# Schedule of the seven-product column groups of the down projection in the second feed-forward pass, and the first store of their DRAM sums

A Trainium2 kernel in Tile, reviewed for correctness before it was run.

## The reference

~~~python
import math
import jax, jax.numpy as jnp
from jax import lax
import numpy as np
D_MODEL = 2048
BATCH = 1
SEQ = 256
DEPTH = 2
HEAD_DIM = 128
MIX_WIDTH = D_MODEL
ATTN_HEADS = (MIX_WIDTH // 2) // HEAD_DIM
ATTN_WIDTH = ATTN_HEADS * HEAD_DIM
GMLP_WIDTH = MIX_WIDTH - ATTN_WIDTH
GMLP_GROUPS = 8
GMLP_GROUP_DIM = GMLP_WIDTH // GMLP_GROUPS
CHUNK = 128
DILATED_BRANCHES = ((128, 1), (512, 4), (2048, 16))
ROPE_THETA = 10000.0
D_FF = 4 * D_MODEL
NORM_EPS = 1e-6
LN_EPS = 1e-5
IN_WIDTH = 3 * ATTN_WIDTH + 2 * GMLP_WIDTH
kernel_name = "hybrid_dilated_attn_gmlp_trunk"
def rms_norm(x, g):
    xf = x.astype(jnp.float32)
    y = xf * lax.rsqrt(jnp.mean(xf * xf, axis=-1, keepdims=True) + NORM_EPS)
    return (y * g.astype(jnp.float32)).astype(x.dtype)
def layer_norm(x, g, b):
    xf = x.astype(jnp.float32)
    mu = jnp.mean(xf, axis=-1, keepdims=True)
    xc = xf - mu
    var = jnp.mean(xc * xc, axis=-1, keepdims=True)
    y = xc * lax.rsqrt(var + LN_EPS) * g.astype(jnp.float32) + b.astype(jnp.float32)
    return y.astype(x.dtype)
def rotary(x, pos):
    half = HEAD_DIM // 2
    inv_freq = ROPE_THETA ** (-jnp.arange(half, dtype=jnp.float32) / half)
    ang = pos.astype(jnp.float32)[:, None] * inv_freq[None, :]
    cos = jnp.cos(ang)[None, :, None, :]
    sin = jnp.sin(ang)[None, :, None, :]
    xf = x.astype(jnp.float32)
    x1, x2 = xf[..., :half], xf[..., half:]
    return jnp.concatenate([x1 * cos - x2 * sin, x2 * cos + x1 * sin], axis=-1).astype(x.dtype)
def dilated_branch(q, k, v, window, dilation):
    B, S, H, Dh = q.shape
    blk = window // dilation
    span = dilation * blk
    s_pad = -(-S // span) * span
    nb = s_pad // span
    pad = ((0, 0), (0, s_pad - S), (0, 0), (0, 0))
    def blocks(t):
        return jnp.pad(t, pad).reshape(B, nb, blk, dilation, H, Dh)
    def with_prev(t):
        prev = jnp.concatenate([jnp.zeros_like(t[:, :1]), t[:, :-1]], axis=1)
        return jnp.concatenate([prev, t], axis=2)
    qb = blocks(q)
    kc = with_prev(blocks(k))
    vc = with_prev(blocks(v))
    scores = jnp.einsum('bnqrhd,bnkrhd->bnrhqk', qb, kc,
                        preferred_element_type=jnp.float32) * (Dh ** -0.5)
    qi = jnp.arange(blk)[:, None]
    kj = jnp.arange(2 * blk)[None, :]
    dist = qi - kj + blk
    key_idx = jnp.arange(nb)[:, None, None] * blk - blk + kj[None]
    valid = (dist >= 0)[None] & (dist <= blk)[None] & (key_idx >= 0)
    scores = jnp.where(valid[None, :, None, None], scores, -jnp.inf)
    m = jnp.max(scores, axis=-1, keepdims=True)
    p = jnp.exp(scores - m)
    l = jnp.sum(p, axis=-1, keepdims=True)
    o = jnp.einsum('bnrhqk,bnkrhd->bnqrhd', p / l, vc.astype(jnp.float32))
    lse = jnp.transpose((m + jnp.log(l))[..., 0], (0, 1, 4, 2, 3))
    o = o.reshape(B, s_pad, H, Dh)[:, :S]
    lse = lse.reshape(B, s_pad, H)[:, :S]
    return o, lse
def dilated_attention(q, k, v):
    outs, lses = [], []
    for window, dilation in DILATED_BRANCHES:
        o, lse = dilated_branch(q, k, v, window, dilation)
        outs.append(o)
        lses.append(lse)
    w = jax.nn.softmax(jnp.stack(lses, axis=0), axis=0)
    return jnp.einsum('nbsh,nbshd->bshd', w, jnp.stack(outs, axis=0))
def chunked_gmlp(u, v, ln_g, ln_b, w_s, b_s):
    B, S, _ = u.shape
    nc = S // CHUNK
    v = layer_norm(v.reshape(B, S, GMLP_GROUPS, GMLP_GROUP_DIM), ln_g, ln_b)
    v = v.reshape(B, nc, CHUNK, GMLP_GROUPS, GMLP_GROUP_DIM)
    causal = jnp.tril(jnp.ones((CHUNK, CHUNK), dtype=w_s.dtype))
    sp = jnp.einsum('gts,bcsgd->bctgd', w_s * causal[None], v) \
        + jnp.transpose(b_s)[None, None, :, :, None]
    out = u.reshape(B, nc, CHUNK, GMLP_GROUPS, GMLP_GROUP_DIM) * sp
    return out.reshape(B, S, GMLP_WIDTH)
def setup_inputs(seed: int = 0) -> dict:
    key = jax.random.key(seed)
    ks = jax.random.split(key, 13)
    f32 = jnp.float32
    nrm = lambda k, shape, s: jax.random.normal(k, shape, f32) * s
    return {
        "x": nrm(ks[0], (BATCH, SEQ, D_MODEL), 1.0),
        "norm1_g": 1.0 + nrm(ks[1], (DEPTH, D_MODEL), 0.02),
        "w_in": nrm(ks[2], (DEPTH, D_MODEL, IN_WIDTH), D_MODEL ** -0.5),
        "gmlp_ln_g": 1.0 + nrm(ks[3], (DEPTH, GMLP_GROUPS, GMLP_GROUP_DIM), 0.02),
        "gmlp_ln_b": nrm(ks[4], (DEPTH, GMLP_GROUPS, GMLP_GROUP_DIM), 0.02),
        "w_spatial": nrm(ks[5], (DEPTH, GMLP_GROUPS, CHUNK, CHUNK), CHUNK ** -0.5),
        "b_spatial": 1.0 + nrm(ks[6], (DEPTH, GMLP_GROUPS, CHUNK), 0.1),
        "w_out": nrm(ks[7], (DEPTH, MIX_WIDTH, D_MODEL), MIX_WIDTH ** -0.5),
        "norm2_g": 1.0 + nrm(ks[8], (DEPTH, D_MODEL), 0.02),
        "w_up": nrm(ks[9], (DEPTH, D_MODEL, D_FF), D_MODEL ** -0.5),
        "w_down": nrm(ks[10], (DEPTH, D_FF, D_MODEL), D_FF ** -0.5),
        "final_g": 1.0 + nrm(ks[11], (D_MODEL,), 0.02),
    }
def reference(x, norm1_g, w_in, gmlp_ln_g, gmlp_ln_b, w_spatial, b_spatial,
              w_out, norm2_g, w_up, w_down, final_g):
    B, S, _ = x.shape
    pos = jnp.arange(S, dtype=jnp.int32)
    splits = [ATTN_WIDTH, 2 * ATTN_WIDTH, 3 * ATTN_WIDTH, 3 * ATTN_WIDTH + GMLP_WIDTH]
    for l in range(DEPTH):
        h = rms_norm(x, norm1_g[l])
        z = h @ w_in[l]
        q, k, v, gu, gv = jnp.split(z, splits, axis=-1)
        heads = (B, S, ATTN_HEADS, HEAD_DIM)
        q = rotary(q.reshape(heads), pos)
        k = rotary(k.reshape(heads), pos)
        attn = dilated_attention(q, k, v.reshape(heads)).reshape(B, S, ATTN_WIDTH)
        gm = chunked_gmlp(jax.nn.gelu(gu), jax.nn.gelu(gv), gmlp_ln_g[l], gmlp_ln_b[l],
                          w_spatial[l], b_spatial[l])
        mix = jnp.concatenate([attn.astype(x.dtype), gm.astype(x.dtype)], axis=-1)
        x = x + mix @ w_out[l]
        h2 = rms_norm(x, norm2_g[l])
        x = x + jnp.square(jax.nn.relu(h2 @ w_up[l])) @ w_down[l]
    return rms_norm(x, final_g)
_drawn_inputs = setup_inputs
def setup_inputs(seed=0):
    import zlib
    import numpy as np
    out = dict(_drawn_inputs(seed))
    spreads = {}
    factors = {'norm1_g': 3.218, 'gmlp_ln_g': 7.991, 'gmlp_ln_b': 8.0, 'final_g': 8.41, 'norm2_g': 8.0}
    for name, (base, spread) in spreads.items():
        noise = np.random.default_rng([zlib.crc32(name.encode()), seed]).standard_normal(out[name].shape)
        drawn = base * np.exp(spread * noise) if base else spread * noise
        out[name] = __import__('jax').numpy.asarray(drawn.astype(out[name].dtype))
    for name, factor in factors.items():
        out[name] = (out[name] * factor).astype(out[name].dtype)
    return out
~~~

## The kernel before

This version passed the check below.

Parts that the change does not touch are left out, as marked.

~~~python
import math
from contextlib import ExitStack
import concourse.bass as bass
import concourse.tile as tile
from concourse import mybir
from concourse._compat import with_exitstack
F32 = mybir.dt.float32
F32R = mybir.dt.float32r
I32 = mybir.dt.int32
AF = mybir.ActivationFunctionType
OP = mybir.AluOpType
AX = mybir.AxisListType
P = 128
D = 2048
S = 256
DEPTH = 2
KC = D // P
NH = 8
AW = NH * P
INW = 5 * AW
DFF = 4 * D
NORM_EPS = 1e-6
LN_EPS = 1e-5
SCALE = P ** -0.5
GC0 = math.sqrt(2.0 / math.pi)
GC1 = GC0 * 0.044715
MAGIC = float(0x5F3759DF)
BRANCHES = ((128, 1), (512, 4), (2048, 16))
NEG = -1.0e30
RAW_BUFS = 7
HI_BUFS = 6
LO_BUFS = 6
FRONT = ("cosR", "nr", "rv2", "rt2", "nhalf", "mx", "den")
BUDGET = 1.2
ORDER = {1: ((7, 10), (13, 14)), 6: ((12, 15), (2, 3), (7, 8)), 7: ((7, 10), (2, 3)), 8: ()}
FINAL = (7, 7, 6)
LAST = (4, 6, 8, 10, 0, 2, 12, 14)
USUAL = ((7, 9), (2, 3), (13, 14))
WARM = 11
HALVES = 5
BEHIND, BETWEEN = 3, 2
D_SCORES, D_NORM, D_TURN, D_VALUES = 2, 1, 3, 2
def constants():
    import numpy as np
    half = P // 2
    inv = (10000.0 ** (-np.arange(half, dtype=np.float64) / half)).astype(np.float32)
    ang = (np.arange(S, dtype=np.float32)[:, None] * inv[None, :]).astype(np.float64)
    cos, sin = np.cos(ang).T, np.sin(ang).T
    cos = np.concatenate([cos, cos], 0)
    sin = np.concatenate([-sin, sin], 0)
    d = P + np.arange(P)[:, None] - np.arange(2 * P)[None, :]
    n = np.zeros(d.shape)
    for window, dilation in BRANCHES:
        n += (d >= 0) & (d <= window) & (d % dilation == 0)
    mask = np.where(n > 0, np.log(np.maximum(n, 1)), NEG)
    tri = np.triu(np.ones((P, P)))
    return np.concatenate([cos, sin, mask, tri, np.eye(P)], 1).astype(np.float32)
@with_exitstack
def trunk(ctx: ExitStack, tc: tile.TileContext, layout, xT, consts, gains, w, b_sp, w_sp, out):
    nc = tc.nc
    ctx.enter_context(tc.manual_schedule())
    cp = ctx.enter_context(tc.tile_pool(name="cp", bufs=1))
    wp = ctx.enter_context(tc.tile_pool(name="wp", bufs=1))
    fp = ctx.enter_context(tc.tile_pool(name="fp", bufs=1))
    hp = ctx.enter_context(tc.tile_pool(name="hp", bufs=1))
    tp = ctx.enter_context(tc.tile_pool(name="tp", bufs=1))
    dp = ctx.enter_context(tc.tile_pool(name="dp", bufs=1, space=bass.MemoryType.DRAM))
    pacc = ctx.enter_context(tc.tile_pool(name="pacc", bufs=1, space=bass.MemoryType.PSUM))
    paux = ctx.enter_context(tc.tile_pool(name="paux", bufs=4, space=bass.MemoryType.PSUM))
    vec, act, pe = nc.vector, nc.scalar, nc.tensor
    ARENA = {}
    for tag, size, copies in (("spb", 1024, 1), ("wsp", 1024, 1), ("vt", 2048, 1), ("k", 512, 2), ("tmpA", 1024, 1),
                              ("q", 512, 1), ("p1", 512, 1), ("p0", 256, 1), ("pt", 384, 2), ("tmpB", 1024, 1)):
        ARENA[tag] = [sum(a[1] * a[2] for a in ARENA.values()), size, copies, 0]
    FIRST = 4096
    shared = [None]
    ar = tp.tile([P, sum(a[1] * a[2] for a in ARENA.values()) - FIRST], F32, name="ar")
    inner_flat = ar[:, 0:2048]
    inner = inner_flat.rearrange("p (k t) -> p k t", k=NH)
    stage, stage_one = ar[:, 2048:3840], ar[:, 3840:4096]
    rest_sums = ar[:, 4096:5120].rearrange("p (k t) -> p k t", k=4)
    def new_shared(dtype):
        shared[0] = tp.tile([P, FIRST], dtype, name="shared", tag="shared", bufs=1)
    def t32(name, shape, bufs=1, tag=None):
        if (tag or name) in ARENA:
            a = ARENA[tag or name]
            o = a[0] + a[3] % a[2] * a[1]
            a[3] += 1
            t = shared[0][:, o:o + math.prod(shape)] if o < FIRST else ar[:, o - FIRST:o - FIRST + math.prod(shape)]
            return t if len(shape) == 1 else t.rearrange("p (a b) -> p a b", a=shape[0])
        pool = fp if (tag or name) in FRONT else tp
        return pool.tile([P, *shape], F32, name=name, tag=tag or name, bufs=bufs)
    bank_at = [0]
    def acc_bank(i=None, of=4):
        if i is None:
            i = bank_at[0] = (bank_at[0] + 1) % of
        return pacc.tile([P, 512], F32, name=f"acc{i}", tag=f"acc{i}")
    def aux_bank():
        return paux.tile([P, 512], F32, name="aux", tag="aux")
    class Sub:
        loads, frees = True, 1
        def __init__(self, *spec):
            self.i = len(layout)
            self.kc, self.n = spec[-2:]
            layout.append(spec)
        def load(self, parts):
            self.raw = wp.tile([P, 1024], F32, name="raw", tag="raw", bufs=RAW_BUFS)
            m = 1024 // parts
            for j in range(parts):
                nc.sync.dma_start(self.raw[:, j * m:(j + 1) * m], w[self.i][:, j * m:(j + 1) * m])
        def high(self, parts, between=None):
            self.h = wp.tile([P, 1024], F32R, name="hi", tag="hi", bufs=HI_BUFS)
            self.hi = self.h.rearrange("p (k n) -> p k n", n=self.n)
            m = 1024 // parts
            for j in range(parts):
                if between and j:
                    between()
                act.activation(self.h[:, j * m:(j + 1) * m], self.raw[:, j * m:(j + 1) * m], AF.Copy)
        def low(self, parts, between=None):
            lo = wp.tile([P, 1024], F32R, name="lo", tag="lo", bufs=LO_BUFS)
            self.lo = lo.rearrange("p (k n) -> p k n", n=self.n)
            m = 1024 // parts
            for j in range(parts):
                r = slice(j * m, (j + 1) * m)
                if between and j:
                    between()
                vec.tensor_tensor(lo[:, r], self.raw[:, r], self.h[:, r].bitcast(F32), op=OP.subtract)
    class Top(Sub):
        def high(self, parts):
            h = wp.tile([P, 1024], F32R, name="hi", tag="hi", bufs=HI_BUFS)
            self.hi = h[:, 0:512].rearrange("p (k n) -> p k n", k=2)
            act.activation(self.hi, self.left(), AF.Copy)
        def low(self, parts):
            lo = wp.tile([P, 1024], F32R, name="lo", tag="lo", bufs=LO_BUFS)
            self.lo = lo[:, 0:512].rearrange("p (k n) -> p k n", k=2)
            vec.tensor_tensor(self.lo, self.left(), self.hi.bitcast(F32), op=OP.subtract)
        def left(self):
            return self.raw.rearrange("p (k n) -> p k n", k=2)[:, :, 0:256]
        def right(self):
            return self.raw.rearrange("p (k n) -> p k n", k=2)[:, :, 256:512]
        frees = 0
    class Bottom(Sub):
        left, right, frees = Top.left, Top.right, 0
    class Sums(Sub):
        loads = False
        def __init__(self, top, bottom, second):
            self.top, self.bottom, self.second = top, bottom, second
            self.n = 512
        def high(self, parts):
            t, b = self.top, self.bottom
            self.raw = (b if self.second else t).raw
            if not self.second:
                vec.tensor_tensor(t.left(), t.right(), t.left(), op=OP.subtract)
                vec.tensor_tensor(t.right(), b.right(), t.right(), op=OP.subtract)
            Sub.high(self, 1)
            if not self.second:
                vec.tensor_tensor(b.right(), b.right(), t.left(), op=OP.subtract)
                vec.tensor_tensor(b.left(), b.right(), b.left(), op=OP.subtract)
    con = cp.tile([P, 1024], F32, name="con")
    cols = cp.tile([P, (2 * DEPTH + 1) * KC + 2 * DEPTH * NH], F32, name="cols")
    g_all = cols[:, 0:(2 * DEPTH + 1) * KC].rearrange("p (a b) -> p a b", b=KC)
    lnb = cols[:, (2 * DEPTH + 1) * KC:].rearrange("p (a b c) -> p a b c", a=DEPTH, b=2)
    cos, sin = con[:, 0:256], con[:, 256:512]
    mask, tri, ident = con[:, 512:768], con[:, 768:896], con[:, 896:1024]
    ones = cp.tile([P, P], F32, name="ones")
    x = cp.tile([P, KC, S], F32, name="x")
    hs = hp.tile([P, KC, 2, S], F32R, name="hs")
    warm = cp.tile([P, 2], F32, name="warm")
    queue, due, behind = [], [], []
    now = [0]
    def later(delay, cost, fn):
        queue.append((now[0] + delay, cost, fn))
    def soon(delay, fn):
        due.append((now[0] + delay, fn))
    def run_due(calls=due):
        for item in [i for i in calls if i[0] <= now[0]]:
            calls.remove(item)
            item[1]()
    def run_queue(budget):
        while queue and queue[0][0] <= now[0] and budget > 0:
            _, cost, fn = queue.pop(0)
            budget -= cost
            fn()
    def run_until(done):
        while not done():
            queue.pop(0)[2]()
    def flush():
        for calls in (due, behind):
            while calls:
                calls.pop(0)[1]()
        run_until(lambda: not queue)
    class Norm:
        def __init__(self, g):
            self.g = g
            self.acc = []
            self.folded = False
        def chunks(self, c):
            self.chunks_high(c)
            self.chunks_low(c)
        def chunks_high(self, c, n=2):
            for j in range(c, c + n):
                act.activation(hs[:, j, 0, :], x[:, j, :], AF.Copy, scale=g_all[:, self.g, j:j + 1])
        def chunks_low(self, c, n=2):
            for j in range(c, c + n):
                vec.scalar_tensor_tensor(hs[:, j, 1, :], x[:, j, :], g_all[:, self.g, j:j + 1],
                                         hs[:, j, 0, :].bitcast(F32), op0=OP.mult, op1=OP.subtract)
        def square(self, c, alone=False):
# ... lines 208 to 215 left out
            else:
                vec.tensor_tensor(self.acc[0], self.acc[0], sq, op=OP.add)
        def gain(self, c):
            for j in range(c, c + 2):
                act.activation(x[:, j, :], x[:, j, :], AF.Copy, scale=g_all[:, self.g, j:j + 1])
        def fold(self):
            a, = self.acc
            vec.tensor_tensor(a[:, 0, :], a[:, 0, :], a[:, 1, :], op=OP.add)
            self.folded = True
        def factor(self, root=None):
# ... lines 226 to 233 left out
        def spread(self, copy=True):
# ... lines 235 to 241 left out
            act.activation(self.R, self.ps[:, 0:S], AF.Copy)
    def rsqrt(e, y, src, scale, eps, shape, root=None):
        tag = "x".join(map(str, shape))
        v = t32("rv", shape, tag=f"rv{tag}")
        t = t32("rt", shape, tag=f"rt{tag}")
        if root is not None:
            act.activation(y, src, AF.Sqrt, bias=root, scale=scale)
        vec.tensor_scalar(v, src, scale, eps, op0=OP.mult, op1=OP.add)
        if root is not None:
            vec.reciprocal(y, y)
        else:
            vec.tensor_scalar(t.bitcast(I32), v.bitcast(I32), 1, None, op0=OP.logical_shift_right)
            e.tensor_scalar(y.bitcast(I32), t.bitcast(I32), -1.0, MAGIC, op0=OP.mult, op1=OP.add)
        for _ in range(3 if root is None else 1):
            if e is vec:
                vec.scalar_tensor_tensor(t, y, -0.5, y, op0=OP.mult, op1=OP.mult)
                vec.tensor_tensor(t, t, v, op=OP.mult)
                vec.scalar_tensor_tensor(y, t, 1.5, y, op0=OP.add, op1=OP.mult)
                continue
            e.tensor_tensor(t, y, y, op=OP.mult)
            e.tensor_tensor(t, t, v, op=OP.mult)
            e.tensor_scalar(t, t, -0.5, 1.5, op0=OP.mult, op1=OP.add)
            e.tensor_tensor(y, y, t, op=OP.mult)
    steps = []
# ... lines 266 to 359 left out
    def new_half(cell):
        cell[0] = tp.tile([P, NH, 2, S], F32R, name="half", tag="half", bufs=2)
    def gelu(z, u, then):
        act.activation(u, z, AF.Square)
        def inner():
            vec.scalar_tensor_tensor(u, u, GC0 / (4 * GC1), z, op0=OP.add, op1=OP.mult)
            act.activation(u, u, AF.Tanh, scale=8 * GC1)
            soon(1, outer)
# ... lines 368 to 372 left out
    def update(norm, c, ps, final, last):
        alone = last and final and c == KC - 2
        for j in range(2) if alone else [slice(0, 2)]:
            xj = x[:, c + j, :] if alone else x[:, c:c + 2, :]
            vec.tensor_tensor(xj, xj, ps[j][:, 0:S] if alone else pair(ps)[:, j, :], op=OP.add)
        if final:
            if not last:
# ... lines 380 to 383 left out
    def layer(l, n1, n2, n3, last):
        par = {}
        def start():
# ... lines 387 to 394 left out
            par["spb"], par["wsp"] = sb, ws
            nc.gpsimd.tensor_tensor(ws, ws, tri[:, None, :].to_broadcast([P, NH, P]), op=OP.mult)
            par["vt"] = t32("vt", [2, AW])
            par["heads"] = par["normed"] = 0
        def shift():
            for i in range(2):
# ... lines 401 to 403 left out
                for g in range(4 * i, 4 * i + 4):
                    sb = par["spb"][:, g, :]
                    vec.scalar_tensor_tensor(sb, ps[:, (g - 4 * i) * P:(g - 4 * i + 1) * P], lnb[:, l, 1, g:g + 1], sb,
                                             op0=OP.mult, op1=OP.add)
        if l:
            mark(start)
# ... lines 410 to 427 left out
        def after_qk(name, j, ps):
# ... lines 429 to 435 left out
            vec.tensor_tensor(sw, sw, n1.sin[:, None, :].to_broadcast([P, 2, S]), op=OP.mult)
            vec.tensor_tensor(o, o, sw, op=OP.add)
            qk[name] = o
            if name == "q":
                q, k = qk["q"], qk["k"]
                later(D_SCORES, 3.0, lambda: scores(j, q, k))
        def scores(j, q, k):
# ... lines 443 to 454 left out
            for n, (s, p, w) in enumerate(((s1, p1, S), (s0, p0, P))):
                vec.scalar_tensor_tensor(p, s[:, 0:2 * w].rearrange("p (a b) -> p a b", a=2), SCALE,
                                         mask[:, None, 2 * P - w:].to_broadcast([P, 2, w]), op0=OP.mult, op1=OP.add)
                vec.tensor_reduce(m[:, n, :], p, axis=AX.X, op=OP.max, negate=True)
                for h in range(2):
                    act.activation(p[:, h, :], p[:, h, :], AF.Exp, bias=m[:, n, h:h + 1],
# ... lines 461 to 468 left out
        def turn(j, p1, p0):
            pts = []
            for h in range(2):
                ps = aux_bank()
                for n, src in enumerate((p0[:, h, :], p1[:, h, 0:P], p1[:, h, P:S])):
                    pe.transpose(ps[:, n * P:(n + 1) * P], src, ident)
                pt = t32("pt", [3 * P], bufs=2)
                act.activation(pt, ps[:, 0:3 * P], AF.Copy)
# ... lines 477 to 480 left out
        def values(j, pts):
# ... lines 482 to 492 left out
            par["heads"] += 1
        def to_half(t, c, src, wait=False):
            act.activation(t[:, c:c + 2, 0, :], src, AF.Copy)
            def low():
                vec.tensor_tensor(t[:, c:c + 2, 1, :], src, t[:, c:c + 2, 0, :].bitcast(F32), op=OP.subtract)
            if wait:
                behind.append((now[0] + 1, low))
            else:
                low()
        def after_gv(c, ps):
# ... lines 503 to 505 left out
            def then(u, z):
                run_until(lambda: par["heads"] == 4)
                if c == 0:
                    par["y"] = t32("gy", [2, AW], tag="vt")
                    par["mv"] = t32("mv", [2, NH, 2])
                vec.scalar_tensor_tensor(par["y"][:, :, c:c + 512], u, 1.0, z, op0=OP.add, op1=OP.mult)
                later(1, 1.5, lambda: stats(c // P))
            gelu(z, u, then)
        def stats(g0):
            y, mv = par["y"], par["mv"]
            st = t32("bst", [2, 4, 6])
            for tt in range(2):
                for g in range(4):
                    vec.bn_stats(st[:, tt, g, :], y[:, tt, (g0 + g) * P:(g0 + g + 1) * P])
            for tt in range(2):
                for g in range(4):
                    vec.bn_aggr(mv[:, tt, g0 + g, :], st[:, tt, g, :])
            later(0, 1.0, lambda: layer_norm(g0))
        def layer_norm(g0):
            y, mv = par["y"], par["mv"]
            r = t32("lr", [2, 4])
            rsqrt(nc.gpsimd, r, mv[:, :, g0:g0 + 4, 1], 1.0, LN_EPS, [2, 4])
            for g in range(4):
                for tt in range(2):
                    yg = y[:, tt, (g0 + g) * P:(g0 + g + 1) * P]
                    nc.gpsimd.tensor_scalar(yg, yg, mv[:, tt, g0 + g, 0:1], r[:, tt, g:g + 1],
                                            op0=OP.subtract, op1=OP.mult)
            par["normed"] += 4
        def spatial(g0):
            run_until(lambda: par["normed"] > g0)
            ps = aux_bank()
            for h in range(2):
                for c in range(2):
                    pe.matmul(ps[:, (2 * h + c) * P:(2 * h + c + 1) * P],
                              lhsT=par["y"][:, c, (g0 + h) * P:(g0 + h + 1) * P],
                              rhs=par["wsp"][:, g0 + h, :], start=(h == 0 and c == 0), stop=True, skip_group_check=True)
            return ps
        def after_gu(c, ps):
            z, u = t32("uz", [2, S], tag="tmpB"), t32("ug", [2, S], tag="tmpA")
            vec.scalar_tensor_tensor(z, pair(ps), 0.5, n1.R[:, None, :].to_broadcast([P, 2, S]), op0=OP.mult, op1=OP.mult)
            def then(u, z):
                ps = spatial(c // P)
                vec.scalar_tensor_tensor(u, u, 1.0, z, op0=OP.add, op1=OP.mult)
                soon(1, lambda: gate(c // P, u, ps))
            gelu(z, u, then)
        def gate(g0, u, ps):
            sp = t32("sp", [2, S], tag="cross", bufs=2)
            for h in range(2):
                g = g0 + h
                vec.scalar_tensor_tensor(sp[:, h, :].rearrange("p (a b) -> p a b", a=2),
                                         ps[:, h * S:(h + 1) * S].rearrange("p (a b) -> p a b", a=2),
                                         lnb[:, l, 0, g:g + 1],
                                         par["spb"][:, g, None, :].to_broadcast([P, 2, P]),
                                         op0=OP.mult, op1=OP.add)
            vec.tensor_tensor(u, u, sp, op=OP.mult)
            if mix_g[0] is None:
                new_half(mix_g)
            to_half(mix_g[0], g0, u)
        base = len(steps)
        natural("w_in", l, 2 * AW, AW, after_v)
        d = 0
        if l == 0:
            d = 9
            for i in range(KC // 4):
                hook(base + 6 + i, lambda i=i: (n1.square(4 * i), n1.square(4 * i + 2)))
            hook(base + 4, start)
        hook(base + d + 2, n1.fold)
        hook(base + d + 3, n1.factor)
        hook(base + d + 6, rope)
        hook(base + d + 8, shift)
        for j in range(4):
            transposed("w_in", l, 0, KC, AW + j * 256, 256, from_hs, lambda c, ps, j=j: after_qk("k", j, ps))
            transposed("w_in", l, 0, KC, j * 256, 256, from_hs, lambda c, ps, j=j: after_qk("q", j, ps))
        natural("w_in", l, 4 * AW, AW, after_gv)
        transposed("w_in", l, 0, KC, 3 * AW, AW, from_hs, after_gu)
        both = from_tiles([mix_a, mix_g], NH)
        transposed("w_out", l, 0, KC, 0, D, both, lambda c, ps: update(n2, c // P, ps, True, False), between=flush)
        hid = [[None] for _ in range(8)]
        def wide(t):
            return t[:, None, :].to_broadcast([P, 2, S])
        def squared():
            n2.spread()
            n2.r2, n2.R2 = t32("nr2", [2]), t32("nR2", [S])
            act.activation(n2.r2, n2.r, AF.Square)
            act.activation(n2.R2, n2.R, AF.Square)
        def after_down(e, c, ps):
            if e == 8:
                update(n3, c, ps, True, last)
            elif c < 12:
                vec.tensor_tensor(pair(ps), pair(ps), wide(n2.R2), op=OP.mult)
                update(n3, c, ps, False, last)
            elif e == 1:
                act.activation(rest_sums[:, c - 12:c - 10, :], pair(ps), AF.Copy)
            else:
                y = rest_sums[:, c - 12:c - 10, :]
                vec.tensor_tensor(y, y, pair(ps), op=OP.add)
        def rest_in(c):
            y = rest_sums[:, c - 12:c - 10, :]
            vec.tensor_tensor(y, y, wide(n2.R2), op=OP.mult)
            vec.tensor_tensor(x[:, c:c + 2, :], x[:, c:c + 2, :], y, op=OP.add)
        def after_up(e):
            def f(c, ps):
                if hid[e][0] is None:
                    new_half(hid[e])
                z = inner[:, c // P:c // P + 2, :]
                if e < 7:
                    act.activation(z, pair(ps), AF.Relu)
                else:
                    vec.scalar_tensor_tensor(z, pair(ps), 0.0, wide(n2.R), op0=OP.max, op1=OP.mult)
                act.activation(z, z, AF.Square)
                to_half(hid[e][0], c // P, z, True)
                if c == 768:
                    summed[0] = False
                    if e == 0:
                        new_shared(F32R)
                        sum_parts[0] = shared[0].rearrange("p (k h t) -> p k h t", k=NH, h=2)
                    later(1, 1.5, sums)
            return f
        def sums():
            a11, a12, a21, a22 = (inner[:, 4 * k:4 * k + 4, t * P:(t + 1) * P] for t in range(2) for k in range(2))
            vec.tensor_tensor(a22, a21, a22, op=OP.add)
            vec.tensor_tensor(a21, a11, a21, op=OP.subtract)
            vec.tensor_tensor(a11, a22, a11, op=OP.subtract)
            vec.tensor_tensor(a12, a12, a11, op=OP.subtract)
            def parts(k):
                to_half(sum_parts[0], k, inner[:, k:k + 2, :])
                summed[0] = k == 6
            for k in range(0, 8, 2):
                later(0, 0.6, lambda k=k: parts(k))
        def combine(place, c, banks, o=None):
            d1, d2, d3, d5, d7, d6, d4 = (place[:, 256 * n:256 * (n + 1)] for n in range(7))
            p1, p2, p3, p5, p7, p6, p4 = o or (d1, d2, d3, d5, d7, d6, d4)
            if o:
                act.activation(d1, p1, AF.Copy)
            vec.tensor_tensor(d2, d1, p2, op=OP.add)
            vec.tensor_tensor(d6, d1, p6, op=OP.add)
            vec.tensor_tensor(d7, d6, p7, op=OP.add)
            vec.tensor_tensor(d6, d6, p5, op=OP.add)
            vec.tensor_tensor(d3, d6, p3, op=OP.add)
            vec.tensor_tensor(d4, d7, d4, op=OP.subtract)
            if o:
                vec.tensor_tensor(d4, d4, p4, op=OP.subtract)
            vec.tensor_tensor(d7, d7, p5, op=OP.add)
            def scale():
                for tt, out in enumerate(((d2, d3), (d4, d7))):
                    for d in out:
                        act.activation(d, d, AF.Copy, scale=n2.r2[:, tt:tt + 1])
            soon(3, scale)
            wait = 6 if o else 7
            soon(wait, lambda: turn_back(c, d2, d4, banks[0]))
            soon(wait + (1 if o else 2), lambda: turn_back(c + 2, d3, d7, banks[1]))
        def turn_back(c, first, second, bank):
            ps = bank()
            for j in range(2):
                for tt, src in enumerate((first, second)):
                    o = j * S + tt * P
                    pe.transpose(ps[:, o:o + P], src[:, j * P:(j + 1) * P], ident)
            soon(1, lambda: update(n3, c, ps, False, last))
        def halves(bank):
            return [bank[:, 0:256], bank[:, 256:512]]
        held = []
        def sevenths():
            if not held:
                held.extend(h for _ in range(4) for h in halves(aux_bank()))
            return held[6:8]
        def slots_first():
            seventh = sevenths()[1]
            return held[0:6] + [seventh]
        def slots_other(g, banks):
            seventh = sevenths()[g - 1]
            banks[:] = [acc_bank(1 - bank_at[0]), acc_bank(2), acc_bank(3)]
            return [h for b in banks for h in halves(b)] + [seventh]
        far = [dp.tile([P, 256 if g == 0 else 7 * 256], F32, name=f"far{l}{g}") for g in range(3)]
        def put(e, g, r):
            src = stage[:, r] if g else stage_one
            nc.gpsimd.dma_start(far[g][:, r], src, **({} if e == max(g, 1) else {"accum_op": OP.add}))
        def seventh_out(e, o):
            act.activation(stage_one, o[6], AF.Copy)
            put(e, 0, slice(0, 256))
        def first_done(e):
            def f(o):
                if e < 7:
                    soon(5, lambda: seventh_out(e, o))
                else:
                    soon(10, lambda: nc.gpsimd.dma_start(stage[:, 1536:1792], far[0]))
                    soon(15, lambda: combine(stage, 0, [aux_bank] * 2, o))
                    for i, c in enumerate((12, 14)):
                        soon(17 + 2 * i, lambda c=c: rest_in(c))
            return f
        def other_done(e, g, banks):
            here = [lambda i=i: acc_bank(i) for i in (2, 3)]
            def rest(o):
                act.activation(stage[:, 1536:1792], o[6], AF.Copy)
                for i in range(4):
                    soon(2 * i, lambda r=slice(512 * i, min(512 * (i + 1), 1792)): move(r))
                if e == FINAL[g]:
                    soon(9, lambda: combine(stage, 4 * g, here))
            def move(r):
                if e < FINAL[g]:
                    put(e, g, r)
                else:
                    nc.gpsimd.dma_start(stage[:, r], far[g][:, r], accum_op=OP.add)
            def f(o):
                for i in range(3):
                    act.activation(stage[:, 512 * i:512 * (i + 1)], banks[i], AF.Copy)
                soon(5, lambda: rest(o))
            return f
        base = len(steps)
        for e in range(9):
            up, down, quick = [], [], []
            if e == 8:
                mark(lambda: bank_at.__setitem__(0, 1))
            if e < 8:
                up = collect(transposed, "w_up", l, 0, KC, e * 1024, 1024, from_hs, after_up(e), of=2)
            if e:
                w = 512 * len(ORDER.get(e, USUAL))
                hidden = [hid[e - 1]]
                down = collect(transposed, "w_down", l, (e - 1) * 1024, 8, w, D - w, from_tiles(hidden, NH),
                               lambda c, ps, e=e, w=w: after_down(e, (c + w) // P, ps),
                               apart=last and e == 8, of=2 if e < 8 else 4,
                               cols=None if e < 8 else [c * P for c in LAST])
                for g, at in enumerate(ORDER.get(e, USUAL)):
                    banks = []
                    quick += zip(at, collect(fast, "w_down", l, (e - 1) * 1024, 512 * g, hidden,
                                             (lambda g=g, banks=banks: slots_other(g, banks)) if g else slots_first,
                                             (0, 2, 4, 6) if g or e == 1 else (6,), range(7) if g or e == 7 else (6,),
                                             other_done(e, g, banks) if g else first_done(e)))
            quick = dict(quick)
            for i, one in enumerate(up + down):
                if i in quick:
                    steps.append(quick[i])
                steps.append(one)
        if last:
            hook(base + 4, lambda: act.activation(warm[:, 0:1], ones[:, 0:1], AF.Sqrt))
        hook(base, n2.fold)
        hook(base + 1, n2.factor)
        hook(base + 2, squared)
    hooks = {}
    def hook(i, fn):
        hooks.setdefault(i, []).append(fn)
    norms = [Norm(i) for i in range(2 * DEPTH + 1)]
    for l in range(DEPTH):
        layer(l, norms[2 * l], norms[2 * l + 1], norms[2 * l + 2], l == DEPTH - 1)
    subs = [u for wt, _, _ in steps if wt is not None for u in (wt if isinstance(wt, tuple) else (wt,))]
    n_load, n_high, n_low, n_raw = [0], [0], [0], [0]
    xv = xT.rearrange("(k p) t -> p k t", p=P)
    def load_more():
        while n_load[0] < len(subs):
            if not subs[n_load[0]].loads:
                n_load[0] += 1
                continue
            if n_raw[0] == RAW_BUFS:
                return
            c = 2 * n_load[0]
            if 0 < c < KC:
                nc.sync.dma_start(x[:, c:c + 2, :], xv[:, c:c + 2, :])
            subs[n_load[0]].load(2 if n_load[0] < HALVES else 1)
            n_load[0] += 1
            n_raw[0] += 1
    def high_to(n, parts=1):
        while n_high[0] < min(n, len(subs)):
            if not subs[n_high[0]].loads:
                low_to(n_high[0] - subs[n_high[0]].second)
            subs[n_high[0]].high(parts)
            n_high[0] += 1
    def low_to(n, parts=1):
        while n_low[0] < min(n, len(subs)):
            subs[n_low[0]].low(parts)
            n_raw[0] -= subs[n_low[0]].frees
            n_low[0] += 1
    nc.scalar.dma_start(x[:, 0:1, :], xv[:, 0:1, :])
    nc.scalar.dma_start(cols, gains)
    nc.scalar.dma_start(x[:, 1:2, :], xv[:, 1:2, :])
    vec.memset(ones, 1.0)
    vec.memset(warm[:, 1:2], NORM_EPS)
    act.activation(warm[:, 0:1], ones[:, 0:1], AF.Tanh)
    spare = aux_bank()
    for _ in range(WARM):
        pe.matmul(spare[:, 0:P], lhsT=ones, rhs=ones, start=True, stop=True)
    load_more()
    for i in range(2):
        one = i == 0
        subs[i].high(2, lambda: norms[0].chunks_high(2 * i, 2 - one))
        subs[i].low(2, lambda: norms[0].chunks_low(2 * i, 2 - one))
        if one:
            norms[0].chunks_high(1, 1)
            norms[0].chunks_low(1, 1)
    n_high[0] = n_low[0] = 2
    n_raw[0] -= 2
    done = 0
    for n, (wt, mm, after) in enumerate(steps):
        now[0] = done
        if wt is None:
            mm()
        else:
            ahead = min(2 + max(done - 10, 0) // 2, LO_BUFS - 2)
            if done + 2 < KC // 2:
                norms[0].chunks(2 * done + 4)
            high_to(min(done + 2 + ahead, HALVES), 2)
            high_to(done + 2 + ahead)
            run_due()
            low_to(min(done + 1 + ahead, HALVES), 2)
            low_to(done + 1 + ahead)
            run_due(behind)
            load_more()
            mm()
            done += len(wt) if isinstance(wt, tuple) else 1
            if after is not None:
                after()
        for fn in hooks.get(n, []):
            fn()
        run_queue(BUDGET)
    flush()
    n = norms[-1]
    n.factor(warm[:, 1:2])
    n.spread(copy=False)
    ov = out.rearrange("(k p) t -> p k t", p=P)
    for c, w in [(0, 1), (1, 1)] + [(c, 2) for c in range(2, KC, 2)]:
        r = slice(c, c + w)
        vec.tensor_tensor(x[:, r, :], x[:, r, :], n.ps[:, None, 0:S].to_broadcast([P, w, S]), op=OP.mult)
        nc.sync.dma_start(ov[:, r, :], x[:, r, :])
def kernel(x, norm1_g, w_in, gmlp_ln_g, gmlp_ln_b, w_spatial, b_spatial, w_out, norm2_g, w_up, w_down, final_g):
    import numpy as np
    import concourse.bacc as bacc
    from concourse.bass_utils import run_bass_kernel_spmd
    a = {k: np.asarray(v) for k, v in locals().items() if k not in ("np", "bacc", "run_bass_kernel_spmd")}
    gains = np.stack([v for l in range(DEPTH) for v in (a["norm1_g"][l], a["norm2_g"][l])] + [a["final_g"]])
    norm = np.stack([a["gmlp_ln_g"], a["gmlp_ln_b"]], 1)
    arrays = {
        "xT": a["x"][0].T,
        "consts": constants(),
        "gains": np.concatenate([gains.reshape(-1, P).T, norm.reshape(-1, P).T], 1),
        "b_sp": a["b_spatial"],
        "w_sp": a["w_spatial"].transpose(0, 3, 1, 2),
    }
    arrays = {f"in_{k}": np.ascontiguousarray(v) for k, v in arrays.items()}
    nc = bacc.Bacc("TRN2", target_bir_lowering=False, num_devices=1)
    def dram(k, shape, kind="ExternalInput"):
        return nc.dram_tensor(k, shape, F32, kind=kind).ap()
    ap = {k: dram(k, v.shape) for k, v in arrays.items()}
    count = sum(a[k].size for k in ("w_in", "w_out", "w_up", "w_down")) // (P * 1024)
    layout = []
    with tile.TileContext(nc) as tc:
        trunk(tc, layout, ap["in_xT"], ap["in_consts"], ap["in_gains"], dram("in_w", (count, P, 1024)),
              ap["in_b_sp"], ap["in_w_sp"], dram("out", (D, S), "ExternalOutput"))
    w = np.empty((count, P, 1024), np.float32)
# ... lines 852 to 857 left out
~~~

## The change

The change moves a third 512-column group of `w_down` onto the seven-product fast path in pass `e == 1`. That pass so far ran only two groups this way and multiplied the remaining 1024 columns directly. The three groups get new positions among the ordinary steps: group 1 at (7, 8), group 0 at (10, 17) and group 2 at (13, 14). Since every group now starts at `e == 1`, `put` makes the first store into `far[g]` a plain write at that pass and accumulates afterwards.

~~~diff
--- before.py
+++ after.py
@@ -31,9 +31,9 @@
 HI_BUFS = 6
 LO_BUFS = 6
 FRONT = ("cosR", "nr", "rv2", "rt2", "nhalf", "mx", "den")
 BUDGET = 1.2
-ORDER = {1: ((7, 10), (13, 14)), 6: ((12, 15), (2, 3), (7, 8)), 7: ((7, 10), (2, 3)), 8: ()}
+ORDER = {1: ((10, 17), (7, 8), (13, 14)), 6: ((12, 15), (2, 3), (7, 8)), 7: ((7, 10), (2, 3)), 8: ()}
 FINAL = (7, 7, 6)
 LAST = (4, 6, 8, 10, 0, 2, 12, 14)
 USUAL = ((7, 9), (2, 3), (13, 14))
 WARM = 11
@@ -677,9 +677,9 @@
             return [h for b in banks for h in halves(b)] + [seventh]
         far = [dp.tile([P, 256 if g == 0 else 7 * 256], F32, name=f"far{l}{g}") for g in range(3)]
         def put(e, g, r):
             src = stage[:, r] if g else stage_one
-            nc.gpsimd.dma_start(far[g][:, r], src, **({} if e == max(g, 1) else {"accum_op": OP.add}))
+            nc.gpsimd.dma_start(far[g][:, r], src, **({} if e == 1 else {"accum_op": OP.add}))
         def seventh_out(e, o):
             act.activation(stage_one, o[6], AF.Copy)
             put(e, 0, slice(0, 256))
         def first_done(e):
~~~

## The check

The check is the build for the chip, then a run in the instruction-level simulator with its race detector on. The run must end, and the outputs must be finite and agree with the reference within bounds. The ways it can end:

A. it passes
B. a data race: two accesses to the same memory (SBUF, PSUM or DRAM) that nothing orders, a PSUM bank conflict among them
C. a semaphore race: a wait that different increments can meet, or an increment or clear that is not ordered with a wait and can change what the wait sees
D. deadlock or hang: instructions wait on each other for ever, whether the build finds the cycle, the simulator stops, or the run times out
E. NaN or inf turns up in an output or on the way
F. wrong values: finite, but they differ from the reference by more than the check allows
G. a read of memory that was never written or still holds another tile's data, or an access out of bounds
H. the build refuses the kernel: no space, an operand or instruction that the hardware rules do not allow, or a check of the builder such as low-precision accumulation
I. the chip stops the program with an error

## The review, before the run

**Bookkeeping.**
- With three groups `w` is 1536, so the direct part of pass 1 covers columns 12 to 15 in units of P. `after_down` then only takes the branch that copies into `rest_sums`.
- The direct part shrinks from 8 weight blocks to 4, and the new group adds 4, so `count` still matches the layout.
- `up + down` has 16 + 4 = 20 entries. Positions 10 and 17 both exist and no step is dropped.
- `far[2]` is first written at `e == 1` without `accum_op` and accumulated for e = 2 to 5. At `FINAL[2] == 6` it is added into `stage`. This is consistent.

**Accumulator banks, safe.** `slots_other` borrows `acc_bank(1 - bank_at[0])`. At (7, 8) the group ends and its copies are emitted before ordinary step 8 claims that bank. Pass 6 already uses the same places. (13, 14) lies inside one chunk, as before.

**`stage`, safe.** Let group 1 finish at count D. Its `rest` runs at D+5 and its last `move` at D+11. Group 2 writes `stage` at about D+18. Tile orders the DMAs with the later copies.

**Auxiliary banks, the doubtful place.** `held` is the eight halves of the four aux banks.
- Group 0 takes `held[0:6] + [seventh]` with `seventh = sevenths()[1]`, which is `held[7]`.
- Group 2 takes `sevenths()[g - 1]` with g = 2, which is also `held[7]`. Group 1 takes `held[6]`.

Two groups therefore share one half bank for their seventh product, and only the schedule keeps them apart. Every old entry does so. `USUAL` has group 0 at (7, 9) and group 2 at (13, 14). Pass 6 has (12, 15) and (7, 8).

In the new entry group 0 is open from 10 to 17, and group 2 runs at 13 and 14 inside that span.

The body of `fast` is not shown, but its shape follows from the classes. `Top` and `Bottom` reshape a 1024-wide block with k=2 and n=512, so one pair covers two of the four row blocks of each half. Each pair has its own two `Sums`. A group of 1024 rows thus has two pairs and two places in `ORDER`. Each step most likely contributes half of the contraction to all seven products.

With that reading the trip through `held[7]` in pass 1 is:
1. At position 10, group 0 starts slot 6 and leaves half of its p4.
2. At 13, group 2's slot 6 is in its start list `(0, 2, 4, 6)`, so it overwrites `held[7]`. The PSUM page of the Trainium skill says such a start clears the written bits of the bank and overwrites what it addresses.
3. At 14, group 2 completes its own p4, and `rest` copies it out correctly five counts later, before 17.
4. At 17, group 0 adds its second half without a start, onto group 2's p4.

`seventh_out` then puts "group 2's p4 plus half of group 0's p4" into `far[0]`. `combine` subtracts it into `d4`, so a 128-token by 256-column block of the residual is wrong in each layer. PE order and Tile's dependencies make every access ordered, so no race is reported and the numbers stay finite.

**Second hazard at 17.** `sum_parts[0]` is one buffer. Ordinary step 15 of pass 1 ends the last up chunk, where `if c == 768` sets `summed[0] = False` and queues `sums` for `hid[1]`. All earlier fast positions are at most 15, hence before that point. Position 17 comes after it but still needs the sums of `hid[0]`.

By the budget, `sums` (cost 1.5) runs after step 16 and the `parts` calls are still queued. If `fast` waits on `summed[0]` in each step, the wait would force the new sums in, and p3, p5, p6 and p7 would pair `hid[1]` sums with `hid[0]` weights. If it waits only in the first step, this one escapes.

**Other classes.** The aux tiles are first taken at position 7, as before, so there is no new slot cycle. No unwritten memory is read. Shapes and dtypes are unchanged. So a build refusal is unlikely.

**Magnitude.** The wrong term is a full partial product of one of eight passes, far above rounding.

Least trust: `(10, 17)` around `(13, 14)` with the shared `held[7]`.

A 6, B 2, C 0.5, D 1.5, E 1, F 85, G 1.5, H 2, I 0.5.
Forecast: F

## The result

The version gave wrong values.

~~~text
output 0 (1, 256, 2048): relative error 3.051e-01 (under 2e-2 is asked for); farthest at (0, 154, 70): -28.6569766998291 for 0.5116891860961914
~~~

## The repair

A later version passed the same check. Against the failing version:

~~~diff
--- before.py
+++ after.py
@@ -26,25 +26,25 @@
 GC1 = GC0 * 0.044715
 MAGIC = float(0x5F3759DF)
 BRANCHES = ((128, 1), (512, 4), (2048, 16))
 NEG = -1.0e30
 RAW_BUFS = 7
 HI_BUFS = 6
 LO_BUFS = 6
 FRONT = ("cosR", "nr", "rv2", "rt2", "nhalf", "mx", "den")
 BUDGET = 1.2
-ORDER = {1: ((10, 17), (7, 8), (13, 14)), 6: ((12, 15), (2, 3), (7, 8)), 7: ((7, 10), (2, 3)), 8: ()}
+ORDER = {1: ((9, 11), (5, 6), (13, 14)), 6: ((12, 15), (2, 3), (7, 8)), 7: ((7, 10), (2, 3)), 8: ()}
 FINAL = (7, 7, 6)
 LAST = (4, 6, 8, 10, 0, 2, 12, 14)
 USUAL = ((7, 9), (2, 3), (13, 14))
 WARM = 11
 HALVES = 5
-BEHIND, BETWEEN = 3, 2
+BEHIND, BETWEEN = 2, 1
 D_SCORES, D_NORM, D_TURN, D_VALUES = 2, 1, 3, 2
 def constants():
     import numpy as np
     half = P // 2
     inv = (10000.0 ** (-np.arange(half, dtype=np.float64) / half)).astype(np.float32)
     ang = (np.arange(S, dtype=np.float32)[:, None] * inv[None, :]).astype(np.float64)
     cos, sin = np.cos(ang).T, np.sin(ang).T
     cos = np.concatenate([cos, cos], 0)
     sin = np.concatenate([-sin, sin], 0)
@@ -608,36 +608,39 @@
                 if hid[e][0] is None:
                     new_half(hid[e])
                 z = inner[:, c // P:c // P + 2, :]
                 if e < 7:
                     act.activation(z, pair(ps), AF.Relu)
                 else:
                     vec.scalar_tensor_tensor(z, pair(ps), 0.0, wide(n2.R), op0=OP.max, op1=OP.mult)
                 act.activation(z, z, AF.Square)
                 to_half(hid[e][0], c // P, z, True)
+                if e == 0 and c == 512:
+                    new_shared(F32R)
+                    sum_parts[0] = shared[0].rearrange("p (k h t) -> p k h t", k=NH, h=2)
+                    later(1, 1.0, lambda: sums([0]))
                 if c == 768:
                     summed[0] = False
-                    if e == 0:
-                        new_shared(F32R)
-                        sum_parts[0] = shared[0].rearrange("p (k h t) -> p k h t", k=NH, h=2)
-                    later(1, 1.5, sums)
+                    later(1, 1.5, lambda: sums([0, 1] if e else [1]))
             return f
-        def sums():
-            a11, a12, a21, a22 = (inner[:, 4 * k:4 * k + 4, t * P:(t + 1) * P] for t in range(2) for k in range(2))
+        def sums(ps):
+            n, i = 2 * len(ps), 2 * ps[0]
+            a11, a12, a21, a22 = (inner[:, 4 * k + i:4 * k + i + n, t * P:(t + 1) * P] for t in range(2) for k in range(2))
             vec.tensor_tensor(a22, a21, a22, op=OP.add)
             vec.tensor_tensor(a21, a11, a21, op=OP.subtract)
             vec.tensor_tensor(a11, a22, a11, op=OP.subtract)
             vec.tensor_tensor(a12, a12, a11, op=OP.subtract)
             def parts(k):
                 to_half(sum_parts[0], k, inner[:, k:k + 2, :])
                 summed[0] = k == 6
             for k in range(0, 8, 2):
-                later(0, 0.6, lambda k=k: parts(k))
+                if k % 4 // 2 in ps:
+                    later(0, 0.6, lambda k=k: parts(k))
         def combine(place, c, banks, o=None):
             d1, d2, d3, d5, d7, d6, d4 = (place[:, 256 * n:256 * (n + 1)] for n in range(7))
             p1, p2, p3, p5, p7, p6, p4 = o or (d1, d2, d3, d5, d7, d6, d4)
             if o:
                 act.activation(d1, p1, AF.Copy)
             vec.tensor_tensor(d2, d1, p2, op=OP.add)
             vec.tensor_tensor(d6, d1, p6, op=OP.add)
             vec.tensor_tensor(d7, d6, p7, op=OP.add)
             vec.tensor_tensor(d6, d6, p5, op=OP.add)
@@ -710,19 +713,20 @@
                     act.activation(stage[:, 512 * i:512 * (i + 1)], banks[i], AF.Copy)
                 soon(5, lambda: rest(o))
             return f
         base = len(steps)
         for e in range(9):
             up, down, quick = [], [], []
             if e == 8:
                 mark(lambda: bank_at.__setitem__(0, 1))
             if e < 8:
-                up = collect(transposed, "w_up", l, 0, KC, e * 1024, 1024, from_hs, after_up(e), of=2)
+                up = collect(transposed, "w_up", l, 0, KC, e * 1024, 1024, from_hs, after_up(e), of=2,
+                             cols=None if e else (0, 512, 256, 768))
             if e:
                 w = 512 * len(ORDER.get(e, USUAL))
                 hidden = [hid[e - 1]]
                 down = collect(transposed, "w_down", l, (e - 1) * 1024, 8, w, D - w, from_tiles(hidden, NH),
                                lambda c, ps, e=e, w=w: after_down(e, (c + w) // P, ps),
                                apart=last and e == 8, of=2 if e < 8 else 4,
                                cols=None if e < 8 else [c * P for c in LAST])
                 for g, at in enumerate(ORDER.get(e, USUAL)):
                     banks = []
~~~

## Which parts matter

Each of these was run through the same check:

- only the part of the repair at lines 35 to 35 (from `ORDER = {1: ((10, 17), (7, 8), (13, 14)), 6: ((12, 15), (2, 3), (7, 8)`) of the failing version: passed the check
- only the part of the repair at lines 41 to 41 (from `BEHIND, BETWEEN = 3, 2`) of the failing version: gave wrong values, as before
- only the part of the repair at lines 617 to 625 (from `if c == 768:`) of the failing version: gave wrong values, as before
- only the part of the repair at lines 719 to 719 (from `up = collect(transposed, "w_up", l, 0, KC, e * 1024, 1024, from_hs, af`) of the failing version: gave wrong values, as before

## Why

Two column groups share one PSUM half bank for their seventh product, and the new schedule opens one group inside the other. `slots_first` takes `sevenths()[1]` for group 0, which is `held[7]`. `slots_other` takes `sevenths()[g - 1]`, which is also `held[7]` for g = 2. No printed line tests whether the half bank is free, so the positions in `ORDER` have to keep the two apart.

In the failing line `1: ((10, 17), (7, 8), (13, 14))`, group 0 runs before ordinary steps 10 and 17, and group 2 before steps 13 and 14. The body of `fast` is left out. The classes and the two positions per group indicate that each of its two steps adds half of the contraction. The repaired `sums` also works in two parts at e == 0, chunks 0, 1, 4, 5 and chunks 2, 3, 6, 7, which fits that reading.

On that reading pass `e == 1` goes as follows:

1. At 10, group 0 starts its seventh slot and leaves half of its p4 in `held[7]`.
2. At 13, group 2 starts its own seventh slot, because 6 is in `(0, 2, 4, 6)`. The start overwrites group 0's half.
3. At 14, group 2 completes its p4. Its `rest` copies it into `stage` before 17.
4. At 17, group 0 adds its second half without a start, on top of group 2's finished p4.

`seventh_out` then stores that mixture in `far[0]`. It comes back into `stage[:, 1536:1792]`, and `combine` subtracts it in `vec.tensor_tensor(d4, d7, d4, op=OP.subtract)`. No other result uses p4.

`turn_back(c, d2, d4, banks[0])` with c = 0 puts d4 at tokens 128 to 255 and columns 0 to 255. The farthest element, (0, 154, 70), lies in that block. Every access is ordered and every number finite, so the fault shows only as values. The size 3.051e-01 has not been derived. The fault occurs in both layers, and the first layer's error passes through the second.

The repair of line 35 alone passes. With `((9, 11), (5, 6), (13, 14))`, group 0 closes at 11. Its `seventh_out`, due five counts later, must come before group 2's start at 13; the passing run agrees with that. This is a cure for this table and no silencing of the check, but the shared half bank remains, and a later table can bring the fault back.

`BEHIND, BETWEEN`, lines 617 to 625 of the split of `sums` (without its new test in the loop that queues `parts`) and the new `cols` order each gave wrong values alone. None of them is needed. The plain store `if e == 1` is kept in the passing version, so it is not the fault.

The evidence leaves a second path open. Position 17 comes after ordinary step 15, where `c == 768` sets `summed[0] = False` and queues the next `sums`. If the second step of `fast` waits on `summed`, it would read sums of `hid[1]` where it needs those of `hid[0]`. The repair moves group 0 before step 15, which removes this path too.

That path would touch d3, d4 and d7, so the single printed element fits both. A run with group 0 at (10, 15), which keeps the overlap but ends before ordinary step 15, would tell them apart; it was not run. The move of group 1 from (7, 8) to (5, 6) was not tried alone.

## On a chip

It would do harm on a chip as well: the PSUM page of the Trainium skill says that a matmul without the first flag adds wherever an earlier matmul set the written bits, and that mixing groups this way gives wrong numbers and no error. The mixture of two groups' products would therefore be computed silently; this rests on that page, the printed code and the reading of `fast`, and was not run on a chip.

## The review in hindsight

The review forecast F, and the ORDER-only run fits its cause. The deciding step was to work out the slot indices as numbers: `sevenths()[1]` for group 0 and `sevenths()[g - 1]` with g = 2 both give `held[7]`. It then compared spans, "group 0 is open from 10 to 17, and group 2 runs at 13 and 14 inside that span", and checked that older entries had no such overlap.

It also followed p4 through `far[0]` to d4 and predicted one wrong 128-token by 256-column block per layer. The printed element lies in the block that `turn_back` gives to d4.

The half-contraction reading of `fast` was marked as likely and could not be closed, since that body is left out. The second hazard at position 17 was stated with its condition, and the runs do not settle it.

One small step is missing: `held[6]` and `held[7]` are halves of one bank, so a start in one clears the written bits of the other. Group 1 was already closed, so nothing follows from it here.

## What to carry to other kernels

When a schedule table is edited, list for every entry the span from first to last use of each accumulator slot, with slot indices worked out as numbers, and check that the spans of groups sharing a slot do not overlap at all, nested or not, and that no start falls in a bank where another group still has products to add. Count the span up to the copy that empties the slot, not only to the last matmul. Ordering dependencies make such an overlap race-free without making it right. Check also that a step moved later still finds its own inputs, not those queued for the next pass.
